# A change to a kernel

A Trainium2 kernel in raw Bass. Each change is traced through the code before it is run; then its result is given, and at the end why.

## The inputs

From the reference program:

~~~python
D_MODEL = 1024
BATCH = 1
SEQ = 256
DEPTH = 2
HEAD_DIM = 64
SWA_HEADS = 8
SWA_KV_HEADS = 2
SWA_WINDOW = 128
SWA_BLOCK = SWA_WINDOW
RWKV_HEADS = 8
RWKV_DIM = RWKV_HEADS * HEAD_DIM
RWKV_W_LORA = 64
RWKV_A_LORA = 64
RWKV_G_LORA = 128
RWKV_GN_EPS = 64e-5
NSA_HEADS = 16
NSA_KV_HEADS = 4
CMP_LEN = 32
CMP_STRIDE = 16
CMP_HIDDEN = 256
SEL_LEN = 64
N_SEL = 8
NSA_WINDOW = 256
NSA_QBLOCK = 64
N_BRANCH = 3
D_FF = 2816
CONV_WIDTH = 3
NORM_EPS = 1e-6
N_EVEN = (DEPTH + 1) // 2
N_ODD = DEPTH // 2
SWA_Q_COLS = SWA_HEADS * HEAD_DIM
SWA_KV_COLS = SWA_KV_HEADS * HEAD_DIM
SWA_COLS = SWA_Q_COLS + 2 * SWA_KV_COLS
RWKV_SPLITS = (RWKV_DIM, RWKV_DIM, RWKV_DIM, RWKV_W_LORA, RWKV_A_LORA, RWKV_G_LORA)
RWKV_COLS = sum(RWKV_SPLITS)
HY_COLS = SWA_COLS + RWKV_COLS
HY_OUT = SWA_Q_COLS + RWKV_DIM
NSA_KV_COLS = NSA_KV_HEADS * HEAD_DIM
NSA_SPLITS = (NSA_HEADS * HEAD_DIM,) + (NSA_KV_COLS,) * 6 + (NSA_HEADS * N_BRANCH,)
NSA_COLS = sum(NSA_SPLITS)
N_MIXERS = 2
def setup_inputs(seed=0):
    out = dict(first_inputs(seed))
    for name, value in second_inputs(seed + 1).items():
        if name != "x":
            out[name + "_2"] = value
    return out
def setup_inputs(seed=0):
    import zlib
    import numpy as np
    out = dict(_drawn_inputs(seed))
    spreads = {}
    factors = {'swa_sinks': 2.867,
     'rwkv_ln_b': 5.994,
     'nsa_cmp_pos_k': 8.0,
     'ffn_conv_b': 6.701,
     'b_mod_2': 2.996,
     'ssd_conv_b_2': 8.0,
     'ssd_d_2': 8.0,
     'ssd_norm_g_2': 4.263,
     'mla_q_norm_g_2': 8.0,
     'mla_kv_norm_g_2': 8.0,
     'mla_w_uq_2': 2.71,
     'mla_q_head_g_2': 8.0,
     'mla_k_head_g_2': 8.0}
    for name, (base, spread) in spreads.items():
        noise = np.random.default_rng([zlib.crc32(name.encode()), seed]).standard_normal(out[name].shape)
        drawn = base * np.exp(spread * noise) if base else spread * noise
        out[name] = jnp.asarray(drawn.astype(out[name].dtype))
    for name, factor in factors.items():
        out[name] = (out[name] * factor).astype(out[name].dtype)
    return out
~~~

## The kernel

This version passes the check below. Parts that the changes do not touch are left out, as marked.

~~~python
import math
from contextlib import ExitStack
import numpy as np
import concourse.bass as bass
from concourse import mybir
F32 = mybir.dt.float32
F32R = mybir.dt.float32r
I32 = mybir.dt.int32
ALU = mybir.AluOpType
ACT = mybir.ActivationFunctionType
AXX = mybir.AxisListType.X
P = 128
T = 256
NT = T // P
D = 1024
KC = D // P
DFF = 2816
NF = DFF // P
# ... lines 19 to 32 left out
    out, at, pos = [], {}, 0
# ... lines 34 to 36 left out
        at[name] = (pos, a.shape[1])
# ... lines 38 to 86 left out
def ssd_order():
    conv = [c for g in range(8) for c in (32 + g, 40 + g)] + list(range(16, 32))
# ... lines 89 to 98 left out
def lay_out(i):
    i = {k: np.asarray(v) for k, v in i.items()}
    params, at, pos = [], {}, 0
# ... lines 102 to 105 left out
        at[name] = (pos, a.shape[1])
# ... lines 107 to 181 left out
    for l in range(2):
        up = i["ffn_w_up"][l]
# ... lines 184 to 190 left out
        self.sem, self.n = sem, 0
    def count(self, _ins):
        self.n += 1
        return (self.sem, self.n)
SLAB = 100672
H_AT, W_AT, R_AT = 0, 16384, 49152
OUT_AT = (R_AT + 24576, (R_AT, R_AT + 8192, R_AT + 16384))
def build(nc, dram, out, pat, cat):
    V, A, E, G = nc.vector, nc.scalar, nc.tensor, nc.gpsimd
    ctx = ExitStack()
    with ctx:
        def sb(name, n, dt=F32):
            return ctx.enter_context(nc.sbuf_tensor(name, [P, n], dt))
# ... lines 204 to 207 left out
        hT_ = sb("hT", KC * T)
        htok_base = (nc.sbuf_base + 31) // 32 * 32
        htok_ = sb("htok", NT * D)
# ... lines 211 to 219 left out
        psum = ctx.enter_context(nc.psum_tensor("psum", [P, 8, 512], F32))
# ... lines 221 to 235 left out
        block = ctx.enter_context(nc.Block())
# ... lines 237 to 243 left out
        hT = hT_[:, :].rearrange("p (k t) -> p k t", k=KC)
        htok = htok_[:, :].rearrange("p (t d) -> p t d", t=NT)
        ident = early[:, 0:P]
        acc = psum[:, 0:4, :].rearrange("p (t b) n -> p t (b n)", t=NT)
# ... lines 248 to 251 left out
        def bank(b):
            return psum[:, b, :]
        def banks(b, n):
            return psum[:, b:b + n, :].rearrange("p b n -> p (b n)")
# ... lines 256 to 268 left out
        def vl(ins):
            p = dve.count(ins)
            V.wait_ge(*p)
            return p
        def al(ins):
            p = act.count(ins)
            A.wait_ge(*p)
            return p
# ... lines 277 to 282 left out
        def _(sp):
            sp.dma_start(early[:, :], dram["early"]).then_inc(early_in, 16)
            for t in range(NT):
                sp.dma_start(x[:, t, :], dram["x"][:, t * D:(t + 1) * D]).then_inc(x_in[t], 16)
        @block.vector
        def _(_e):
            V.memset(eps_col, EPS)
            vl(V.memset(one_col, 1.0).then_inc(dve.sem, 1))
            V.wait_ge(*go)
        cols_set = (dve.sem, dve.n)
        @block.scalar
        def _(_e):
            A.wait_ge(*cols_set)
            al(A.activation(table_col, one_col, ACT.Sqrt).then_inc(act.sem, 1))
            A.wait_ge(*go)
        @block.tensor
        def _(_e):
            E.wait_ge(*go)
# ... lines 301 to 328 left out
            def _(sp):
                sp.wait_ge(*free)
                sp.dma_start(rowb[:, :], dram["rows"][n]).then_inc(row_in, 16)
            return (row_in, 16 * Ring.rows)
        def rstd_of(ss, n, scale, eps, ready):
            @block.vector
            def _(_e):
                V.wait_ge(*ready)
                Ring.p = vl(V.tensor_scalar(ss, ss, scale, eps, ALU.mult, ALU.add).then_inc(dve.sem, 1))
            @block.scalar
            def _(_e):
                A.wait_ge(*Ring.p)
                Ring.p = act.count(A.activation(ss, ss, ACT.Sqrt).then_inc(act.sem, 1))
            @block.vector
            def _(_e):
                V.wait_ge(*Ring.p)
                Ring.p = vl(V.reciprocal(ss, ss).then_inc(dve.sem, 1))
            return Ring.p
        def whole(ap):
            return ap.bitcast(F32)
        def halves(at, n):
            return Region(at).take(2 * n * T, F32R).rearrange("p (a k t) -> p a k t", a=2, k=n)
        def chunk_parts(at):
            return Region(at).take(2 * CHUNK, F32R).rearrange("p (a w) -> p a w", a=2)
        def load_table(func):
            @block.scalar
# ... lines 355 to 360 stand in the diff
            half_sums = small[:, 8:8 + 2 * NT]
            halves_of = [slice(0, 512), slice(512, D)]
            unread = hT_[:, :].rearrange("p (t d) -> p t d", t=NT)
            added, squared, scaled, roots = [], {}, {}, []
            def multiply(t, a, after):
                @block.vector
                def _(_e):
# ... lines 368 to 373 left out
                def _(_e):
                    A.wait_ge(*after)
                    squared[t, a] = act.count(A.activation(unread[:, t, halves_of[a]], acc[:, t, halves_of[a]], ACT.Square,
                                                           accum_out=half_sums[:, 2 * t + a:2 * t + a + 1]).then_inc(act.sem, 1))
            def first_mean(t):
                @block.vector
                def _(_e):
                    V.wait_ge(*squared[t, 0])
                    scaled[t, 2] = dve.count(V.tensor_scalar(half_sums[:, 2 * t:2 * t + 1], half_sums[:, 2 * t:2 * t + 1],
                                                             1.0 / D, EPS, ALU.mult, ALU.add).then_inc(dve.sem, 1))
            def root(t):
                @block.scalar
                def _(_e):
                    A.wait_ge(*scaled[t, 2])
                    A.wait_ge(*squared[t, 1])
                    roots.append(act.count(A.activation(sa[:, t:t + 1], half_sums[:, 2 * t + 1:2 * t + 2], ACT.Sqrt,
                                                        bias=half_sums[:, 2 * t:2 * t + 1], scale=1.0 / D).then_inc(act.sem, 1)))
# ... lines 391 to 423 left out
        def norm_transpose(gain, shift, added, parts, late, bias=None, split_first=None, gate=None):
# ... lines 425 to 427 left out
            def square(n, sums):
                t, ds = THIRDS[n]
                @block.scalar
                def _(_e):
                    A.wait_ge(*added[n])
                    squared.append(al(A.activation(htok[:, t, ds], x[:, t, ds], ACT.Square, accum_out=sums).then_inc(act.sem, 1)))
            def root(t, after, sums, mean):
                @block.scalar
                def _(_e):
                    for point in after:
                        A.wait_ge(*point)
                    roots.append(act.count(A.activation(sx[:, t:t + 1], sums, ACT.Sqrt, bias=mean,
                                                        scale=1.0 / D).then_inc(act.sem, 1)))
            def scale(t):
# ... lines 442 to 454 left out
            scale(0)
            @block.vector
            def _(_e):
                V.wait_ge(*squared[1])
                squared.append(dve.count(V.tensor_scalar(half_sums[:, 0:1], half_sums[:, 0:1], 1.0 / D, EPS, ALU.mult,
                                                         ALU.add).then_inc(dve.sem, 1)))
            root(1, squared[2:4], half_sums[:, 1:2], half_sums[:, 0:1])
            scale(1)
            if split_first is not None:
# ... lines 464 to 474 left out
            def bring(k):
                @block.scalar
                def _(_e):
                    A.wait_ge(*moved[k + 4 if k < 4 else k])
                    bias = 0.0 if shift is None else shift[:, k:k + 1]
                    evacs.append(act.count(A.activation(hT[:, k, :], turned(k), ACT.Identity, bias=bias,
                                                        scale=gain[:, k:k + 1]).then_inc(act.sem, 1)))
# ... lines 482 to 489 left out
            if gate is not None:
                gate_products(gate[0], gate[2])
            turn(range(KC), 0, 0)
# ... lines 493 to 495 left out
            for k in range(KC):
                bring(k)
            if parts is not None:
# ... lines 499 to 501 left out
            if gate is not None:
                gate_copy(gate[1], gate[2])
# ... lines 504 to 536 left out
        def projection(name, n, h, tokens=(), widths={}, wide=(), single=0, gated=False):
# ... lines 538 to 573 left out
            def main(evac, h_pts):
# ... lines 575 to 594 left out
                for c in range(first, n):
# ... lines 596 to 601 left out
                    def _(_e):
# ... lines 603 to 627 left out
                        else:
                            w = wp[home(c)].rearrange("p a (k n) -> p a k n", k=KC)
                            for k in range(KC):
                                for n_, (wa, ha) in enumerate(PASSES):
                                    ins = E.matmul(b[:, 0:T], w[:, wa, k, :], h[:, ha, k, :], start=k + n_ == 0,
                                                   stop=k == KC - 1 and n_ == 2)
# ... lines 634 to 649 left out
        class OutSteps:
            def __init__(self, name, n, lhs, parts_at, wp_at, turns=None):
# ... lines 652 to 655 left out
                self.turns = [k % 3 for k in range(n)] if turns is None else turns
# ... lines 657 to 667 left out
            def w_high(self, k, free=None):
                _s, raw, full = self.chunk(k)
                @block.scalar
                def _(_e):
                    A.wait_ge(*full)
                    for point in self.w_free[self.turns[k]] if free is None else free:
                        A.wait_ge(*point)
                    self.w_high_at[k] = act.count(A.activation(self.wp[self.turns[k]][0], raw, ACT.Copy).then_inc(act.sem, 1))
            def w_low(self, k):
# ... lines 677 to 679 left out
                def _(_e):
                    V.wait_ge(*full)
                    V.wait_ge(*self.w_high_at[k])
                    self.w_at[k] = dve.count(V.tensor_tensor(w[1], raw, whole(w[0]), ALU.subtract).then_inc(dve.sem, 1))
# ... lines 684 to 686 left out
                def _(_e):
                    for point in ready + self.p_free[k % 4]:
                        A.wait_ge(*point)
                    self.lhs_high_at[k] = act.count(A.activation(self.parts[:, 0, k % 4, :], self.lhs[:, k, :], ACT.Copy).then_inc(act.sem, 1))
            def lhs_low(self, k):
                @block.vector
                def _(_e):
                    V.wait_ge(*self.lhs_high_at[k])
                    self.lhs_at[k] = dve.count(V.tensor_tensor(self.parts[:, 1, k % 4, :], self.lhs[:, k, :],
                                                               whole(self.parts[:, 0, k % 4, :]), ALU.subtract).then_inc(dve.sem, 1))
            def product(self, k, after=(), tiles=range(NT), last=True):
                @block.tensor
                def _(_e):
# ... lines 700 to 703 left out
                    for t in tiles:
                        for h in range(2):
                            if h and t and k == self.n - 1:
                                self.done.append(pe.count(ins.then_inc(pe.sem, 1)))
                            for n_, (wa, la) in enumerate(PASSES):
                                ins = E.matmul(acc[:, t, h * 512:(h + 1) * 512], self.parts[:, la, k % 4, t * P:(t + 1) * P],
                                               self.wp[self.turns[k]][wa][:, h * 512:(h + 1) * 512], start=k + n_ == 0,
                                               stop=k == self.n - 1 and n_ == 2)
# ... lines 712 to 717 left out
        def out_project(steps, ready, nxt, feed=None, first=0):
            n = steps.n
            def prepare(k):
                if k not in steps.lhs_at:
                    steps.lhs_high(k, [] if feed is None else [feed(k)])
                    steps.lhs_low(k)
                if k not in steps.w_at:
                    steps.w_high(k)
                    steps.w_low(k)
# ... lines 727 to 750 left out
        def mod_col(l, s, kind):
            a = l * 72 + (3 * s + kind) * 8
            return modT[:, a:a + 8]
        def modulated_gain(l, s):
            @block.vector
            def _(_e):
                V.wait_ge(dve.sem, dve.n)
                vl(V.tensor_scalar(gm, mod_col(l, s, 1), 1.0, None, ALU.add).then_inc(dve.sem, 1))
                Ring.gain = vl(V.tensor_tensor(gm, gm, prm(f"norm_g{l}{s}"), ALU.mult).then_inc(dve.sem, 1))
        def ffn(name, gain, shift, conv=None, row=None, gate=None, mods=range(0)):
            src = dram[name]
            h = halves(H_AT, KC)
            wu = [Region(W_AT + 16384 * u).take(4 * CHUNK, F32R).rearrange("p (a w) -> p a w", a=2) for u in range(2)]
            wd = [chunk_parts(R_AT + 8192 * (j % 2) if j < NF - 1 else R_AT + 24576) for j in range(NF)]
            hr = [Region(R_AT + 16384 + 2048 * u).take(2 * T, F32R).rearrange("p (a w) -> p a w", a=2) for u in (0, 1, 2)]
            due = [[] for _ in range(NF + 1)]
            summed, half_down, second_free = [], [], []
            for n, c in enumerate(mods):
                due[2 + n * (NF - 2) // len(mods)].append(c)
# ... lines 770 to 778 stand in the diff
                if c not in mods:
                    return
                z = Ring.mods % 4
                free = Ring.mod_free[z]
                Ring.mods += 1
                mod_in[c] = z, (mod_full[z], 16 * ((Ring.mods + 3) // 4))
                @block.sync
                def _(sp):
                    for point in free:
                        sp.wait_ge(*point)
                    sp.dma_start(modw[:, z * D:(z + 1) * D], dram["w_mod"][c]).then_inc(mod_full[z], 16)
# ... lines 790 to 792 left out
                def _(_e):
                    A.wait_ge(*full)
                    for point in free:
                        A.wait_ge(*point)
# ... lines 797 to 800 left out
                    def _(_e):
                        Ring.p = act.count(A.activation(wu[j % 2][:, 0, part], raw, ACT.Copy).then_inc(act.sem, 1))
# ... lines 803 to 812 left out
                def _(_e):
                    for point in free:
                        A.wait_ge(*point)
                    Ring.p = act.count(A.activation(wd[j][:, 0, :], raw, ACT.Copy).then_inc(act.sem, 1))
                @block.vector
                def _(_e):
                    V.wait_ge(*Ring.p)
                    down_split[j] = dve.count(V.tensor_tensor(wd[j][:, 1, :], raw, whole(wd[j][:, 0, :]),
                                                              ALU.subtract).then_inc(dve.sem, 1))
# ... lines 822 to 827 left out
                    def _(_e):
                        V.wait_ge(*full)
                        mod_prod[c] = dve.count(V.tensor_tensor(w, w, crow[:, :], ALU.mult).then_inc(dve.sem, 1))
# ... lines 831 to 848 left out
                def _(_e):
                    V.wait_ge(*last)
                    Ring.bias_at = vl(V.tensor_tensor(modT[:, a:a + n], modT[:, a:a + n], prm("b_mod")[:, a:a + n],
                                                      ALU.add).then_inc(dve.sem, 1))
# ... lines 853 to 856 left out
            def pre_a(free):
                if gate is not None:
                    modulated_gain(*gate)
# ... lines 860 to 864 left out
            def late():
                split_up(1, second_free)
            def up_zero(h_pts):
                w = wu[0].rearrange("p a (c k n) -> p a c k n", c=2, k=KC)
                @block.tensor
                def _(_e):
                    E.wait_ge(*up_split[0, 1])
# ... lines 872 to 896 stand in the diff
                @block.tensor
                def _(_e):
                    E.wait_ge(*hid[j])
                    for t in tiles:
                        for g in range(2):
                            if g and t and j == NF - 1:
                                half_down.append(pe.count(ins.then_inc(pe.sem, 1)))
                            for n_, (wa, ha) in enumerate(PASSES):
                                ins = E.matmul(acc[:, t, g * 512:(g + 1) * 512], hr[z][:, ha, t * P:(t + 1) * P],
                                               wd[j][:, wa, g * 512:(g + 1) * 512], start=j == 0 and n_ == 0,
                                               stop=j == NF - 1 and n_ == 2)
                        if t == NT - 1 or j == NF - 1:
                            down[j, t] = pe.count(ins.then_inc(pe.sem, 1))
            def one(name_, j):
# ... lines 911 to 930 stand in the diff
                            V.wait_ge(*Ring.p)
                            Ring.p = dve.count(V.scalar_tensor_tensor(cv[z], gp[z][:, tap:tap + T], one(f"conv_w{conv}{tap}", j),
                                                                      cv[z], ALU.mult, ALU.add).then_inc(dve.sem, 1))
                    tapped = Ring.p
                    mod_products(step)
                    @block.scalar
# ... lines 937 to 951 stand in the diff
                for j in (2, 3):
                    weights(j)
                row_point = load_row(row) if row is not None else Ring.gate_at
                load_table(ACT.Gelu_apprx_tanh if c3 else ACT.Silu)
                if c3:
                    @block.vector
                    def _(_e):
                        for q in range(2):
                            vl(V.memset(gp[q][:, 0:2], 0.0).then_inc(dve.sem, 1))
                    padded_ = (dve.sem, dve.n)
                    @block.scalar
                    def _(_e):
                        A.wait_ge(*padded_)
# ... lines 965 to 967 left out
                for j in range(1, NF):
                    if j + 3 < NF:
# ... lines 970 to 972 left out
                    if j >= 2:
                        split_up(j, [up[j - 2]])
                    pe_up(j, row_point)
                    hidden(j - 1, j)
                    if not c3:
                        mod_products(j)
                    mod_sums(j - 1)
                    if j < NF - 2:
                        pe_down(j - 1)
                    if j == NF - 1:
                        pe_down(j - 2)
                        split_down(j, [])
                    else:
                        split_down(j, [down[j - 2, 1]] if j >= 2 else [h_pts[-1]])
                    if nxt is not None and j == NF - 4:
                        nxt["load_a"]()
                    if nxt is not None and j == NF - 3:
                        nxt["load_b"]()
                hidden(NF - 1, NF)
                if nxt is not None:
                    nxt["pre_a"]([up[NF - 2]])
                mod_sums(NF - 1)
                if nxt is not None:
                    nxt["pre_b"]([up[NF - 1]])
                    load_table(ACT.Sqrt)
                for t in range(NT):
                    for j in (NF - 2, NF - 1):
                        pe_down(j, [t])
                def bias():
                    add_bias()
                add = add_normed if gate is None else add_gated
                return add([down[NF - 1, 0]] + half_down + [down[NF - 1, 1]], row_point), (bias if len(mods) else None)
            return dict(load_a=load_a, load_b=load_b, pre_a=pre_a, pre_b=pre_b, late=late, run=run, gain=gain, shift=shift, h=h,
                        gate=None if gate is None else (mod_col(*gate, 2), 0.5, (5, 7)))
        def attention(units, keys, ready, at, swap=0):
            ar = Region(at)
            s_buf = [ar.take(4 * keys).rearrange("p (h k) -> p h k", h=4) for _ in range(3)]
            pT = [[[ar.take(4 * P) for _ in range(u_blocks)] for u_blocks in
                   [max(u["blocks"] for u in units if u["branch"] == b) for b in sorted({u["branch"] for u in units})]]
                  for _ in range(2)]
            st = ar.take(3 * 16)
            state = {"s_free": [go] * 2, "p_free": [go] * 3, "t_free": go, "o_free": [go] * 2,
                     "pT_free": [go] * 2}
# ... lines 1016 to 1031 left out
            def exponentials(n, u):
# ... lines 1033 to 1039 left out
                def _(_e):
                    V.wait_ge(*u["scores"])
                    V.wait_ge(*state["p_free"][n % 3])
                    if u["dist"] is not None:
# ... lines 1044 to 1051 left out
                    if u.get("sinks") is not None:
                        vl(V.tensor_tensor(mx, mx, u["sinks"], ALU.max).then_inc(dve.sem, 1))
                        vl(V.tensor_tensor(xtra, u["sinks"], mx, ALU.subtract).then_inc(dve.sem, 1))
                    Ring.p = vl(V.tensor_scalar(nm, mx, -u["scale"], None, ALU.mult).then_inc(dve.sem, 1))
                @block.scalar
                def _(_e):
                    A.wait_ge(*Ring.p)
                    for i in range(4):
                        src = s[:, i, 0:nk] if u["dist"] is not None else sc[:, i // 2, i % 2, 0:nk]
                        p = act.count(A.activation(s[:, i, 0:nk], src, ACT.Exp, bias=nm[:, i:i + 1],
                                                  scale=u["scale"], accum_out=rs[:, i:i + 1]).then_inc(act.sem, 1))
                    if u["dist"] is None:
                        state["s_free"][q] = p
                    if u.get("sinks") is not None:
                        p = act.count(A.activation(xtra, xtra, ACT.Exp).then_inc(act.sem, 1))
                    u["exp"] = p
            def normalize(n, u):
# ... lines 1069 to 1073 left out
                def _(_e):
                    V.wait_ge(*u["exp"])
                    if u.get("sinks") is not None:
                        vl(V.tensor_tensor(rs, rs, xtra, ALU.add).then_inc(dve.sem, 1))
                    vl(V.reciprocal(rs, rs).then_inc(dve.sem, 1))
                    if u.get("gates") is not None:
# ... lines 1080 to 1105 left out
            def outputs(u):
# ... lines 1107 to 1109 left out
                def _(_e):
                    E.wait_ge(*u["transposed"])
                    E.wait_ge(*state["o_free"][z])
                    for i in range(4):
                        o = ob[(i % 2) * HD:(i % 2 + 1) * HD, (i // 2) * P:(i // 2 + 1) * P]
                        todo = [(v, b) for v in u["parts"] for b in range(v["blocks"])]
                        for m, (v, b) in enumerate(todo):
# ... lines 1117 to 1124 left out
                def _(_e):
                    V.wait_ge(*u["summed"])
                    state["o_free"][z] = dve.count(V.tensor_copy(
                        u["out"], ob[:, 0:2 * P].rearrange("p (c n) -> p c n", c=2)).then_inc(dve.sem, 1))
# ... lines 1129 to 1145 left out
        def hybrid():
            h = halves(H_AT, KC)
# ... lines 1148 to 1150 left out
            return dict(load_a=load_a, load_b=load_b, pre_a=pre_a, pre_b=pre_b, late=late, run=run, gain=early[:, P:P + KC], shift=None, h=h)
        def hybrid_run(h_pts, project, nxt):
# ... lines 1153 to 1161 left out
            wa, glo = g_[:, 0:T], g_[:, T:2 * T]
# ... lines 1163 to 1176 left out
            def _(_e):
                V.wait_ge(params_in, 16)
                vl(V.tensor_scalar(omm, mu, -1.0, 1.0, ALU.mult, ALU.add).then_inc(dve.sem, 1))
                Ring.q = vl(V.tensor_scalar(omka, prm("k_a"), -1.0, 1.0, ALU.mult, ALU.add).then_inc(dve.sem, 1))
            coef = Ring.q
            at = {}
            def beside(c):
# ... lines 1184 to 1230 left out
                    def _(_e):
                        A.wait_ge(*at["g_sum"])
                        at["g"] = act.count(A.activation(g_, banks(0, 2), ACT.Copy).then_inc(act.sem, 1))
                    @block.vector
                    def _(_e):
                        V.wait_ge(*at["cum"])
                        at["prev"] = dve.count(V.tensor_tensor(t1_, cum_, ld_, ALU.subtract).then_inc(dve.sem, 1))
                if c in (7, 8):
                    @block.scalar
                    def _(_e):
                        A.wait_ge(*at["k"])
                        for n in (2 * c - 14, 2 * c - 13):
                            at["square"] = act.count(A.activation(t2[:, n, :], k[:, n, :], ACT.Square,
                                                                  scale=prm("k_k")[:, n:n + 1]).then_inc(act.sem, 1))
# ... lines 1245 to 1263 left out
                    def _(_e):
                        A.wait_ge(*at["norm"])
                        at["root"] = act.count(A.activation(hn, bank(2)[:, 0:16], ACT.Sqrt).then_inc(act.sem, 1))
                if c == 11:
# ... lines 1268 to 1273 left out
                    def _(_e):
                        for n in range(2, 4):
                            at["blend"] = act.count(A.activation(bon[:, n, :], a[:, n, :], ACT.Identity,
                                                                 scale=prm("k_a")[:, n:n + 1],
                                                                 bias=omka[:, n:n + 1]).then_inc(act.sem, 1))
                if c == 12:
# ... lines 1280 to 1290 left out
                    def _(_e):
                        A.wait_ge(*at["prev"])
                        at["e_prev"] = act.count(A.activation(t1_, t1_, ACT.Exp, scale=decay).then_inc(act.sem, 1))
                if c == 13:
# ... lines 1295 to 1302 left out
                    def _(_e):
                        A.wait_ge(*at["norm"])
                        at["e_inv"] = act.count(A.activation(t2_, cum_, ACT.Exp, scale=-decay).then_inc(act.sem, 1))
                if c == 14:
# ... lines 1307 to 1312 left out
                    def _(_e):
                        at["e"] = act.count(A.activation(ld_, cum_, ACT.Exp, scale=decay).then_inc(act.sem, 1))
                if c == 15:
                    @block.vector
                    def _(_e):
                        at["a"] = dve.count(V.scalar_tensor_tensor(a_, kk_, -1.0, a_, ALU.mult, ALU.mult).then_inc(dve.sem, 1))
# ... lines 1319 to 1326 left out
                    def _(_e):
                        A.wait_ge(consts_in, 16)
                        for n in range(4):
                            at["hrk"] = act.count(A.activation(hrk[:, n, :], cst("headsum"), ACT.Copy,
                                                               scale=prm("r_k")[:, n:n + 1]).then_inc(act.sem, 1))
                if c == 16:
                    @block.vector
                    def _(_e):
                        V.wait_ge(*at["k"])
                        at["rk"] = dve.count(V.tensor_tensor(bon_, r_, k_, ALU.mult).then_inc(dve.sem, 1))
# ... lines 1337 to 1363 left out
                    def _(_e):
                        V.wait_ge(*at["bonus"])
                        at["bon"] = dve.count(V.tensor_tensor(bon_, banks(0, 2), v_, ALU.mult).then_inc(dve.sem, 1))
            def evac(c, b, p):
                if c < 14:
# ... lines 1369 to 1371 left out
                    def _(_e):
                        A.wait_ge(*p)
                        A.wait_ge(*coef)
                        Ring.q = act.count(A.activation(dst, b[:, 0:T], ACT.Copy, scale=omm[:, m:m + 1]).then_inc(act.sem, 1))
# ... lines 1376 to 1471 left out
            def _(_e):
                E.wait_ge(*state["s_free"][0])
                E.wait_ge(*at["kb"])
                at["L"] = gram(kap, bet, 2)
# ... lines 1476 to 1482 left out
            def _(_e):
                E.wait_ge(*state["s_free"][1])
                at["LT"] = gram(bet, kap, 0)
# ... lines 1486 to 1549 left out
                    def _(_e):
                        A.wait_ge(*Ring.p)
                        bank_free[b] = [act.count(A.activation(dst[:, t, :], bank(b), ACT.Copy).then_inc(act.sem, 1))]
            tok_done = (act.sem, act.n)
            extra = {1: (kh, kap, "upper", MT, "MT"), 2: (bet, rh, "upper_in", A1, "A1"), 3: (kh, rh, "upper_in", A2, "A2")}
            for l in range(1, LEVELS):
# ... lines 1556 to 1579 left out
                if l == 1:
                    @block.scalar
                    def _(_e):
                        A.wait_ge(crow_in, 16)
                        al(A.activation(crow[:, :], crow[:, :], ACT.Silu).then_inc(act.sem, 1))
# ... lines 1585 to 1629 left out
                if l == 4:
# ... lines 1631 to 1657 left out
                    def _(_e):
                        A.wait_ge(*at["bon"])
                        for c in range(4):
                            at["gg"] = act.count(A.activation(v[:, c, :], g[:, c, :], ACT.Copy,
                                                              scale=prm("ln_g")[:, c:c + 1]).then_inc(act.sem, 1))
# ... lines 1663 to 1763 left out
            def _(_e):
                A.wait_ge(*at["G", 1])
                A.wait_ge(*xt_ready[1])
                at["gt", 1] = act.count(A.activation(GT[1], G[1], ACT.Copy).then_inc(act.sem, 1))
# ... lines 1768 to 1780 left out
            def _(_e):
                A.wait_ge(*at["G", 2])
                at["gt", 2] = act.count(A.activation(GT[2], G[2], ACT.Copy).then_inc(act.sem, 1))
# ... lines 1784 to 1836 left out
                def _(_e):
                    A.wait_ge(*at["own", t])
                    moved.append(act.count(A.activation(yc[:, t], pairs(bank(t)), ACT.Copy).then_inc(act.sem, 1)))
# ... lines 1840 to 1862 left out
                def _(_e):
                    A.wait_ge(*centered[t])
                    squared.append(act.count(A.activation(sq[:, t], yc[:, t], ACT.Square).then_inc(act.sem, 1)))
# ... lines 1866 to 1873 left out
                def _(_e):
                    A.wait_ge(*Ring.q)
                    roots.append(act.count(A.activation(sq_sums[:, t, :], sq_sums[:, t, :], ACT.Sqrt).then_inc(act.sem, 1)))
# ... lines 1877 to 2085 left out
                def _(_e):
                    A.wait_ge(*at["short_max", t])
                    at["short_exp", t] = act.count(A.activation(cs[t], cs[t], ACT.Exp).then_inc(act.sem, 1))
# ... lines 2089 to 2394 left out
        def ssd():
# ... lines 2396 to 2402 left out
            return dict(load_a=load_a, load_b=load_b, pre_a=gained_a, pre_b=pre_b, late=late, run=run, gain=gm, shift=mod_col(0, 1, 0), h=h,
                        gate=(mod_col(0, 1, 2), 1.0, (6, 7)))
        def ssd_run(h_pts, project, nxt):
# ... lines 2406 to 2417 left out
            cv = [htok_[:, 2 * (T + 4) + q * T:2 * (T + 4) + (q + 1) * T] for q in range(2)]
# ... lines 2419 to 2444 left out
                def _(_e):
                    for n in ns:
                        vl(V.scalar_tensor_tensor(u3, u3, 1.0 / n, u2, ALU.add, ALU.mult).then_inc(dve.sem, 1))
# ... lines 2448 to 2457 left out
                    def _(_e):
                        A.wait_ge(*Ring.p)
                        at["t_free", t] = act.count(A.activation(xt[t][:, 4 * n * P:(4 * n + 4) * P], bank(t), ACT.Copy).then_inc(act.sem, 1))
# ... lines 2461 to 2472 left out
                def _(_e):
                    A.wait_ge(*at["G"])
                    g_made[gi] = act.count(A.activation(Gs[:, gi, :], bank(2 + gi % 2), ACT.Copy).then_inc(act.sem, 1))
            def beside(c):
# ... lines 2477 to 2511 left out
                if c == 14:
                    @block.scalar
                    def _(_e):
                        A.wait_ge(*at["floor"])
                        at["log"] = al(A.activation(u1, bias, ACT.Ln).then_inc(act.sem, 1))
                        at["back"] = act.count(A.activation(u2, u1, ACT.Exp, scale=-1.0).then_inc(act.sem, 1))
# ... lines 2518 to 2539 left out
                        at["bias"] = dve.count(V.tensor_tensor(
                            bias.rearrange("p (a n) -> p a n", a=4), u1.rearrange("p (a n) -> p a n", a=4),
                            acum.rearrange("p (a n) -> p a n", a=4)[:, :, 0:32], ALU.subtract).then_inc(dve.sem, 1))
# ... lines 2543 to 2553 left out
                    def _(_e):
                        A.wait_ge(*at["acT"])
                        at["acT"] = act.count(A.activation(acT[0:64, :], bank(1)[0:64, :], ACT.Copy).then_inc(act.sem, 1))
# ... lines 2557 to 2571 left out
            def evac(c, b, p):
                o = order[c]
                if o < 16:
# ... lines 2575 to 2577 left out
                    def _(_e):
                        A.wait_ge(*p)
                        Ring.q = act.count(A.activation(zs[:, o, :], b[:, 0:T], ACT.Silu).then_inc(act.sem, 1))
                    freed = Ring.q
                elif o < 48:
# ... lines 2583 to 2588 left out
                    def _(_e):
# ... lines 2590 to 2593 left out
                        al(A.activation(pad[q][:, 2:T + 2], b[:, 0:T], ACT.Copy).then_inc(act.sem, 1))
                        Ring.q = act.count(A.activation(cv[q], pad[q][:, 0:T], ACT.Copy,
                                                        scale=prm("sconv_w0")[:, tap:tap + 1]).then_inc(act.sem, 1))
                    freed = Ring.q
                    @block.vector
                    def _(_e):
                        V.wait_ge(*Ring.q)
                        for j in range(1, 5):
                            Ring.q = vl(V.scalar_tensor_tensor(cv[q], pad[q][:, j:j + T], prm(f"sconv_w{j}")[:, tap:tap + 1],
                                                               cv[q], ALU.mult, ALU.add).then_inc(dve.sem, 1))
# ... lines 2604 to 2749 left out
            def _(_e):
                V.wait_ge(*sq_free[15])
                vl(V.tensor_reduce(rs, bank(7)[:, 0:32].rearrange("p (a n) -> p a n", n=2), AXX, ALU.add).then_inc(dve.sem, 1))
                at["ms"] = dve.count(V.tensor_scalar(rs, rs, 1.0 / T, EPS, ALU.mult, ALU.add).then_inc(dve.sem, 1))
            @block.scalar
            def _(_e):
                A.wait_ge(*at["ms"])
                at["rms"] = act.count(A.activation(rs, rs, ACT.Sqrt).then_inc(act.sem, 1))
            @block.vector
            def _(_e):
                V.wait_ge(*at["rms"])
                at["rs"] = dve.count(V.reciprocal(rs, rs).then_inc(dve.sem, 1))
# ... lines 2762 to 2786 left out
        def mla():
# ... lines 2788 to 2794 left out
            return dict(load_a=load_a, load_b=load_b, pre_a=gained_a, pre_b=pre_b, late=late, run=run, gain=gm, shift=mod_col(1, 1, 0), h=h,
                        gate=(mod_col(1, 1, 2), 1.0, (6, 7)))
        def mla_run(h_pts, project, nxt):
# ... lines 2798 to 2828 left out
            def _(_e):
# ... lines 2830 to 2837 left out
                c3 = two_pi - c1 - c2
                magic = 12582912.0
                lim = 3.1415925
                for dst, quarter in ((sinr, 0.0), (cosr, 0.25)):
# ... lines 2842 to 2846 left out
                    vl(V.scalar_tensor_tensor(dst, rn, -c3, dst, ALU.mult, ALU.add).then_inc(dve.sem, 1))
# ... lines 2848 to 2851 left out
            def _(_e):
                A.wait_ge(*at["angles"])
                A.activation(sinr, sinr, ACT.Sin)
                at["waves"] = act.count(A.activation(cosr, cosr, ACT.Sin).then_inc(act.sem, 1))
# ... lines 2856 to 2879 left out
                def _(_e):
                    V.wait_ge(*at["turned"])
                    at["TQ"] = dve.count(V.tensor_copy(TQ, bank(6)[:, 128:384]).then_inc(dve.sem, 1))
# ... lines 2883 to 2888 left out
            def up_kv(n):
                w = wkv[n % 2].rearrange("p a (k n) -> p a k n", k=2)
                @block.tensor
                def _(_e):
# ... lines 2893 to 2899 left out
                    for t in range(NT):
# ... lines 2901 to 2904 left out
                        at["up", n, t] = pe.count(ins.then_inc(pe.sem, 1))
                at["kv", n] = at["up", n, 1]
            def k_squares(n):
                for t in range(NT):
                    z = (2 * n + t) % 2
                    @block.scalar
                    def _(_e):
                        A.wait_ge(*at["up", n, t])
# ... lines 2913 to 2932 left out
            def lat_roots(col, n):
                @block.scalar
                def _(_e):
                    A.wait_ge(*at["lat_sum", col])
                    at["lat_root", col] = act.count(A.activation(lat[:, col:col + 2], bank(6)[:, col:col + 2], ACT.Sqrt, bias=eps_col,
                                                                 scale=1.0 / n).then_inc(act.sem, 1))
# ... lines 2939 to 2961 left out
            def k_mean():
# ... lines 2963 to 2970 left out
                def _(_e):
                    A.wait_ge(*at["k_mean"])
                    at["k_root"] = act.count(A.activation(rk, ss, ACT.Sqrt, bias=eps_col, scale=1.0 / 96).then_inc(act.sem, 1))
# ... lines 2974 to 3018 left out
            def keep_v(n):
                for t in range(NT):
                    @block.scalar
                    def _(_e):
                        A.wait_ge(*at["up", n, t])
                        A.wait_ge(*at["lat_rstd", 0])
                        at["v", n, t] = act.count(A.activation(vt[:, t, 512 * (n - 2):512 * (n - 1)], bank(KV_BANKS[n][t]), ACT.Copy,
                                                               scale=lat[:, t:t + 1]).then_inc(act.sem, 1))
# ... lines 3027 to 3053 left out
            def evac(c, b, p):
                if c == 2:
                    @block.scalar
                    def _(_e):
                        A.wait_ge(*p)
                        at["kpe"] = act.count(A.activation(kpe, b[:, 0:64].rearrange("p (t n) -> p t n", t=NT), ACT.Copy).then_inc(act.sem, 1))
                    freed = (at["kpe"],)
                else:
                    parts, k, gain = (kl, c, prm("kv_norm_g")) if c < 2 else (ql, c - 3, prm("q_norm_g"))
                    @block.scalar
                    def _(_e):
                        A.wait_ge(*p)
                        at["lat_high", c] = act.count(A.activation(parts[:, 0, k, :], b[:, 0:T], ACT.Copy,
                                                                  scale=gain[:, k:k + 1]).then_inc(act.sem, 1))
# ... lines 3068 to 3141 left out
            def q_roots():
                @block.scalar
                def _(_e):
                    A.wait_ge(*at["q_sum", 7])
                    A.wait_ge(*at["lat_rstd", 2])
                    for t in range(NT):
                        ins = A.activation(rq[:, 16 * t:16 * t + 16], bank(6)[:, 32 + 16 * t:48 + 16 * t], ACT.Sqrt, bias=eps_col,
                                           scale=lat2[:, 2 + t:3 + t])
# ... lines 3150 to 3195 left out
            def exponentials(n):
# ... lines 3197 to 3202 left out
                def _(_e):
                    V.wait_ge(*at["largest"])
                    at["max"] = dve.count(V.scalar_tensor_tensor(mx, mx, -1.0, by, ALU.mult, ALU.mult).then_inc(dve.sem, 1))
                @block.scalar
                def _(_e):
# ... lines 3208 to 3210 left out
                    for i in range(4):
                        ins = A.activation(s[:, i * T:(i + 1) * T], view[:, i, :], ACT.Exp, bias=mx[:, i:i + 1],
                                           scale=by[:, i:i + 1], accum_out=rs[:, i:i + 1])
# ... lines 3214 to 3359 left out
        def _(sp):
            sp.dma_start(params[:, :], dram["params"]).then_inc(params_in, 16)
        stages[0]["load_b"]()
        @block.sync
        def _(sp):
            sp.dma_start(consts[:, :], dram["consts"]).then_inc(consts_in, 16)
            sp.dma_start(crow[:, :], dram["c_row"]).then_inc(crow_in, 16)
            sp.dma_start(posi[:, :], dram["positions"]).then_inc(posi_in, 16)
        added, bias = [(x_in[t], 16) for t, _ds in THIRDS], None
# ... lines 3369 to 3395 left out
~~~

## The check

Each version is built for the chip and then run in the instruction-level simulator with its race detector on. The run must end, and the outputs must be finite and agree with the reference within bounds. A version can fail by a data race, a semaphore race, a deadlock, NaN or inf, wrong values, a read of memory that it has not written, or a refusal by the build. The simulator fills memory that was never written with NaN and refuses most reads of bytes that still belong to an earlier tile.

## Change 1, to the kernel above

~~~diff
--- before.py
+++ after.py
@@ -355,6 +355,9 @@
             def _(_e):
                 al(A.activation(table_col, one_col, func).then_inc(act.sem, 1))
         PASSES = ((0, 0), (0, 1), (1, 0))
+        def both_parts(b, w_high, w_low, h, k):
+            E.matmul(b.rearrange("p (a t) -> p a t", a=2), w_high, h[:, :, k, :], start=k == 0, stop=False)
+            return E.matmul(b[:, T:2 * T], w_low, h[:, 0, k, :], start=False, stop=k == KC - 1)
         THIRDS = ((0, slice(0, D)), (1, slice(0, 512)), (1, slice(512, D)))
         def add_normed(done, row):
             sa = small[:, 0:NT]
@@ -770,9 +773,12 @@
             sg = [htok_[:, q * T:(q + 1) * T] for q in range(2)]
             cv = [htok_[:, (2 + q) * T:(3 + q) * T] for q in range(2)]
             c3 = conv is not None
-            hf = [htok_[:, 4 * T:5 * T]] * 2 if c3 else cv
-            gp = [htok_[:, 5 * T + 4 + q * (T + 4):6 * T + 6 + q * (T + 4)] for q in range(2)]
+            hf = [htok_[:, (4 + q) * T:(5 + q) * T] for q in range(2)]
+            sums_at = [hT_[:, q * (2 * T + 4):(q + 1) * (2 * T + 4)] for q in range(2)]
+            gp = [z[:, 0:T + 2] for z in sums_at]
+            up_sums = [z[:, 2:2 * T + 2].rearrange("p (g t) -> p g t", g=2) for z in sums_at]
             slot, up_split, down_split, up, down, mult, hid, mod_in, mod_prod = {}, {}, {}, {}, {}, {}, {}, {}, {}
+            up_sum, whole_hid, gate_read = {}, {}, {}
             def weights(j):
                 slot[j] = load(src[j], 3)
             def mod_weights(c):
@@ -872,25 +878,20 @@
                     for k in range(KC):
                         E.wait_ge(*h_pts[k])
                         for g in range(2):
-                            for n_, (wa, ha) in enumerate(PASSES):
-                                ins = E.matmul(bank(4 + 2 * g)[:, 0:T], w[:, wa, g, k, :], h[:, ha, k, :],
-                                               start=k + n_ == 0, stop=k == KC - 1 and n_ == 2)
+                            ins = both_parts(bank(4 + 2 * g), w[:, 0, g, k, :], w[:, 1, g, k, :], h, k)
                     up[0] = pe.count(ins.then_inc(pe.sem, 1))
             def pe_up(j, row_point):
                 w = wu[j % 2].rearrange("p a (c k n) -> p a c k n", c=2, k=KC)
-                b = bank(4 + j % 2)
                 @block.tensor
                 def _(_e):
                     if j >= 2:
-                        E.wait_ge(*mult[j - 2])
+                        E.wait_ge(*up_sum[j - 2])
                     elif gate is not None:
                         E.wait_ge(*row_point)
                     for g in range(2):
                         E.wait_ge(*up_split[j, g])
                         for k in range(KC):
-                            for n_, (wa, ha) in enumerate(PASSES):
-                                ins = E.matmul(b[:, g * T:(g + 1) * T], w[:, wa, g, k, :], h[:, ha, k, :],
-                                               start=k + n_ == 0, stop=k == KC - 1 and n_ == 2)
+                            ins = both_parts(bank(4 + j % 2 + 2 * g), w[:, 0, g, k, :], w[:, 1, g, k, :], h, k)
                     up[j] = pe.count(ins.then_inc(pe.sem, 1))
             def pe_down(j, tiles=range(NT)):
                 z = j % 2 if j < NF - 1 else 2
@@ -911,20 +912,26 @@
                 return prm(name_)[:, j:j + 1]
             def hidden(j, step):
                 z = j % 2
-                gate_in = bank(4 + z)[:, 0:T]
-                value = bank(6)[:, 0:T] if j == 0 else bank(4 + z)[:, T:2 * T]
+                parts_ = [psum[:, 4 + z:8:2, a * T:(a + 1) * T] for a in range(2)]
+                gate_in, value = up_sums[z][:, 0, :], up_sums[z][:, 1, :]
+                @block.vector
+                def _(_e):
+                    V.wait_ge(*up[j])
+                    if j >= 2:
+                        V.wait_ge(*gate_read[z])
+                    up_sum[j] = dve.count(V.tensor_tensor(up_sums[z], parts_[0], parts_[1], ALU.add).then_inc(dve.sem, 1))
                 if not c3:
                     @block.scalar
                     def _(_e):
-                        A.wait_ge(*up[j])
-                        Ring.p = act.count(A.activation(sg[z], gate_in, ACT.Silu).then_inc(act.sem, 1))
+                        A.wait_ge(*up_sum[j])
+                        Ring.p = gate_read[z] = act.count(A.activation(sg[z], gate_in, ACT.Silu).then_inc(act.sem, 1))
                 else:
                     @block.scalar
                     def _(_e):
-                        A.wait_ge(*up[j])
-                        al(A.activation(gp[z][:, 2:T + 2], gate_in, ACT.Copy).then_inc(act.sem, 1))
-                        Ring.p = act.count(A.activation(cv[z], gp[z][:, 0:T], ACT.Identity, scale=one(f"conv_w{conv}0", j),
-                                                        bias=one(f"conv_b{conv}", j)).then_inc(act.sem, 1))
+                        A.wait_ge(*up_sum[j])
+                        Ring.p = gate_read[z] = act.count(A.activation(
+                            cv[z], gp[z][:, 0:T], ACT.Identity, scale=one(f"conv_w{conv}0", j),
+                            bias=one(f"conv_b{conv}", j)).then_inc(act.sem, 1))
                     for tap in (1, 2):
                         @block.vector
                         def _(_e):
@@ -937,15 +944,20 @@
                     def _(_e):
                         A.wait_ge(*tapped)
                         Ring.p = act.count(A.activation(sg[z], cv[z], ACT.Gelu_apprx_tanh).then_inc(act.sem, 1))
+                to = hr[z if j < NF - 1 else 2]
                 @block.vector
                 def _(_e):
                     V.wait_ge(*Ring.p)
-                    V.wait_ge(*up[j])
-                    mult[j] = vl(V.tensor_tensor(hf[z], sg[z], value, ALU.mult).then_inc(dve.sem, 1))
+                    mult[j] = dve.count(V.tensor_tensor(hf[z], sg[z], value, ALU.mult).then_inc(dve.sem, 1))
+                @block.scalar
+                def _(_e):
+                    A.wait_ge(*mult[j])
                     if 2 <= j < NF - 1:
-                        V.wait_ge(*down[j - 2, 1])
-                    to = hr[z if j < NF - 1 else 2]
-                    vl(V.tensor_copy(to[:, 0, :], hf[z]).then_inc(dve.sem, 1))
+                        A.wait_ge(*down[j - 2, 1])
+                    whole_hid[j] = act.count(A.activation(to[:, 0, :], hf[z], ACT.Copy).then_inc(act.sem, 1))
+                @block.vector
+                def _(_e):
+                    V.wait_ge(*whole_hid[j])
                     hid[j] = dve.count(V.tensor_tensor(to[:, 1, :], hf[z], whole(to[:, 0, :]),
                                                        ALU.subtract).then_inc(dve.sem, 1))
             def run(h_pts, nxt):
~~~

### Trace

1. The diff, hunk by hunk.
- Hunk 1 adds `both_parts`: one 512-column matmul plus one 256-column matmul per k into a bank `b`.
- Hunk 2 gives `hf` two slots in `htok_` (columns 1024..1535). It moves `gp` into `hT_` and adds `sums_at` and `up_sums` there, plus the dicts `up_sum`, `whole_hid` and `gate_read`.
- Hunk 3 makes `up_zero` use `both_parts` on banks 4 and 6. `pe_up` uses banks `4 + j % 2 + 2 * g` and waits on `up_sum[j - 2]` instead of `mult[j - 2]`.
- Hunk 4 makes `hidden` add two PSUM views on VectorE into `up_sums[z]`. ScalarE then reads `up_sums` or `gp`.
- Hunk 5 moves the high half of the hidden value to ScalarE (`whole_hid`). VectorE keeps the product and the low half.

2. Arithmetic of `both_parts`. The first matmul has moving operand `h[:, :, k, :]`, shape [128, 2, 256], and output `b.rearrange("p (a t) -> p a t", a=2)`, 512 fp32 or exactly one bank. It leaves w_high·h_high in columns 0..255 and w_high·h_low in 256..511. The second adds w_low·h_high into `b[:, T:2 * T]`. The sum of the halves is the same three products as `PASSES = ((0, 0), (0, 1), (1, 0))`.

3. Accumulation bits. At k=0 the 512-wide matmul has `start=True`, so it clears and then sets every column of the bank. The second has `start=False` and finds its bits set, so it adds. At k=7 the first still has `stop=False`, so no matmul that writes columns 0..255 has `stop=True`. The Trainium skill's PSUM page says `last_mm` has no observable effect and allows a synchronised mid-group read. The values are therefore complete once `up[j]` fires on the final matmul. Each g has its own bank, so no second `start` falls into an open group.

4. Bank reuse, first trips. j=0 writes banks 4 and 6; j=1 writes 5 and 7; j=2 writes 4 and 6 after `E.wait_ge(*up_sum[0])`. j=21 writes 5 and 7 after `up_sum[19]`. The only printed reader of these banks in `hidden` is the new add, which that wait covers. Could bank 7 still belong to the gate's `(5, 7)` at j=1? `elif gate is not None: E.wait_ge(*row_point)` remains, and `row_point` is `Ring.gate_at` where no row is loaded. The copy that sets it is left out, as is the body of `mod_sums`; no verdict rests on them.

5. PSUM slices. `psum[:, 4 + z:8:2, a * T:(a + 1) * T]` gives banks 4 and 6 for z=0, and 5 and 7 for z=1, each view [128, 2, 256]. The output `up_sums[z]` is [128, 2, 256] in `hT_`. Shapes agree, and index g=0 is gate, g=1 is value.

6. Legality of the new add. The line is `V.tensor_tensor(up_sums[z], parts_[0], parts_[1], ALU.add)`. `parts_[0]` is a slice of `psum`, and `parts_[1]` is another slice of `psum`. Both are tensor inputs, neither is a [P, 1] pointer scalar, and the instruction is not a MATCH pair. The Trainium skill's PSUM page states that a VectorE instruction may take at most one tensor input from PSUM; with two, the second reads as zeros on the chip without an error. The old body gave `value` from PSUM and `sg[z]` from SBUF, one PSUM input. The suspicion stays open as a real breach: it occurs in every `hidden(j, ...)`, for every j from 0 to 21 and for both ffn kinds.

7. What the breach would do. If a check on operands exists in the build, the kernel is refused before any run. If the instruction ran as on the chip, `parts_[1]` would vanish: w_high·h_low and w_low·h_high are lost, and the result is the single product of the rounded F32R halves, finite but less precise. If the simulator reads both operands as given, the sum would be right. Which of these applies is not in the printed code.

8. `hT_` space and life. `sums_at[0]` is columns 0..515, `sums_at[1]` is 516..1031, inside 2048. `gp[z]` is 0..257 of its slot, and `up_sums` starts at 2, so the gate lands at 2..257 as the old copy did, and the value at 258..513. The pad in columns 0..1 is set by `V.memset(gp[q][:, 0:2], 0.0)`, and no add overwrites it. The `hT` split that the pads follow is left out. The first add waits `up[0]`, whose matmuls waited on every `h_pts[k]`.

9. Reuse of `up_sums[z]`. At j=2 VectorE waits `gate_read[0]`, set by the ScalarE activation of j=0. The other readers, the taps and `mult[0]`, are on VectorE itself; ScalarE's `whole_hid[0]` waited on `mult[0]` and VectorE waited on `whole_hid[0]` before its low half. So those reads were complete. At the last trip j=21 the same chain runs through j=19.

10. Removed `vl` on the product. VectorE's next use of `hf[z]` follows `V.wait_ge(*whole_hid[j])`; ScalarE counts that only after `A.wait_ge(*mult[j])`. The product is therefore visible. `sg[z]` is rewritten at j+2 by ScalarE, which has already waited `mult[j]`. `hf[z]` at j+2 follows the wait on `whole_hid[j]`. The old conv form had one shared `hf`; the new two slots end at column 1536 of 2048.

11. The `hr` slots and deadlock. For j=2, ScalarE waits `down[0, 1]`; `pe_down(0)` is emitted in iteration j=1, and `hidden(2, 3)` comes in iteration 3. For j=20, `down[18, 1]` is made in iteration 19, since 19 < 20. For j=21 there is no wait and the slot is `hr[2]`. `pe_up(21)` needs `up_sum[19]`, made in iteration 20. No cycle appears.

12. Weighing. Ordering, bank rotation, sizes and the accumulation all close on printed lines. The one breach is step 6: two PSUM tensor inputs on one VectorE instruction, certain on every schedule. A refusal of that illegal operand at build time is met first. Next is a wrong value from a zeroed second input, and least likely is a pass through a simulator that ignores the rule. The forecast is a build refusal.

Verdict before the run: the build refuses it (chance of passing: 14 in 100).

### Result

The version was refused by the build.

~~~text
AssertionError: tensor_tensor: in0 and in1 cannot both be in PSUM; an instruction reads at most one non-scalar input from PSUM (copy one to SBUF first)
  line 3387, in build: added, bias = stage["run"](h_pts, stages[n + 1] if n + 1 < len(stages) else None)
  line 988, in run: hidden(j - 1, j)
  line 917, in hidden: @block.vector
  line 922, in _: up_sum[j] = dve.count(V.tensor_tensor(up_sums[z], parts_[0], parts_[1], ALU.add).then_inc(dve.sem, 1))
~~~

## Trying a fix

Step 6 found this fault: line 922, reached from `hidden(j - 1, j)`, passes `parts_[0]` and `parts_[1]`, both `psum` views, as in0 and in1. One half has to reach SBUF first; `up_sums[z]` already has its shape and its waits. No other printed add repeats the slip.

~~~diff
--- before.py
+++ after.py
@@ -920,5 +920,6 @@
                     if j >= 2:
                         V.wait_ge(*gate_read[z])
-                    up_sum[j] = dve.count(V.tensor_tensor(up_sums[z], parts_[0], parts_[1], ALU.add).then_inc(dve.sem, 1))
+                    vl(V.tensor_copy(up_sums[z], parts_[1]).then_inc(dve.sem, 1))
+                    up_sum[j] = dve.count(V.tensor_tensor(up_sums[z], parts_[0], up_sums[z], ALU.add).then_inc(dve.sem, 1))
                 if not c3:
                     @block.scalar
~~~

The add now has one PSUM input and one SBUF input, and `vl` makes the copy complete before it is read. `up_sum[j]` still follows both PSUM reads, and the copy stands after the `gate_read[z]` wait, so reuse stays ordered. No space is added. The refusal may have hidden a fault in columns 0..255, or in left-out users of `hT_`, `htok_` or bank 7; a pass is more likely. Chance of passing: 77 in 100.

The patched version passed the check.

The pass confirms that one PSUM input beside one SBUF input is accepted and that the copied half, added back, gives values within bounds. It also clears, for this check, the forecast's doubts over columns 0..255 and the left-out users of `hT_`, `htok_` and bank 7; the patched version was not run on a chip. The patch cures the fault and keeps the change, at the price of one more VectorE instruction and its `vl` wait per `hidden` call.

## Why change 1 failed

The deciding rule is the limit of one PSUM tensor input per VectorE instruction, which the builder enforces and the Trainium skill's PSUM page states. It depends on where the operands live, so no wait, bank number or data value could have satisfied it. Before the change, `PASSES` accumulated all three products in the same PSUM columns. No sum of two PSUM halves was needed, and the product read only `value` from PSUM, with `sg[z]` in SBUF.

On a chip. The build refuses this version, so no program exists and nothing reaches a chip.

The trace in hindsight. Step 6 decided it, and it holds. The result settles the doubt left open in step 7: the builder does test the operands, so neither a zeroed second half nor a simulated sum is reached. Step 12 picked the refusal without a printed line showing that test. The refusal itself said nothing of bank 7 in step 4, nor of the ordering in steps 9 to 11. The patched version ran them, and its pass supports both within the check, though the copy behind `Ring.gate_at` and the body of `mod_sums` stay left out.

To carry over. When a change adds a VectorE instruction with two tensor inputs, such as a `tensor_tensor` over matmul results, trace both inputs back to their memory. Two in PSUM are refused, whatever their banks or columns; a [P, 1] scalar operand does not count, nor do the inputs of a MATCH pair. Copy one to SBUF first, or let the matmuls accumulate both into the same PSUM columns, as the old `PASSES` loop did.
